# A change to a kernel

A Trainium2 kernel in raw Bass for eight cores. Each change is traced through the code before it is run; then its result is given, and at the end why.

## The inputs

From the reference program:

~~~python
D_MODEL = 2048
BATCH = 1
SEQ = 512
DEPTH = 1
CHUNK = 64
QBLK = 128
N_MIXERS = 3
EPS = 1e-6
MLA_HEADS = 16
MLA_Q_LORA = 512
MLA_KV_LORA = 512
MLA_NOPE = 128
MLA_ROPE = 64
MLA_V = 128
ROPE_THETA = 10000.0
CONV_WIDTH = 3
SSM_D_INNER = 2 * D_MODEL
SSM_HEAD_DIM = 64
SSM_HEADS = SSM_D_INNER // SSM_HEAD_DIM
SSM_GROUPS = 8
SSM_STATE = 128
SSM_CONV = 4
SSM_CONV_DIM = SSM_D_INNER + 2 * SSM_GROUPS * SSM_STATE
SSM_IN_DIM = 2 * SSM_D_INNER + 2 * SSM_GROUPS * SSM_STATE + SSM_HEADS
MLP_HIDDEN = 4 * D_MODEL
N_MLA_LAYERS = len(range(0, DEPTH, N_MIXERS))
N_CONV_LAYERS = len(range(1, DEPTH, N_MIXERS))
N_SSM_LAYERS = len(range(2, DEPTH, N_MIXERS))
kernel_name = "hybrid_mla_shortconv_ssd_trunk"
~~~

The reference program's inputs, by name, type and shape, before any split over the cores:

~~~text
x: float32 [1, 512, 2048]
c: float32 [1, 2048]
positions: int32 [1, 512]
ada_w: float32 [1, 2, 2048, 6144]
ada_b: float32 [1, 2, 6144]
norm_pre: float32 [1, 2, 2048]
norm_post: float32 [1, 2, 2048]
mla_w_down: float32 [1, 2048, 1088]
mla_q_norm: float32 [1, 512]
mla_w_uq: float32 [1, 512, 3072]
mla_kv_norm: float32 [1, 512]
mla_w_ukv: float32 [1, 512, 4096]
mla_w_o: float32 [1, 2048, 2048]
conv_w_in: float32 [0, 2048, 6144]
conv_w: float32 [0, 3, 2048]
conv_w_out: float32 [0, 2048, 2048]
ssm_w_in: float32 [0, 2048, 10304]
ssm_conv_w: float32 [0, 4, 6144]
ssm_conv_b: float32 [0, 6144]
ssm_dt_bias: float32 [0, 64]
ssm_a_log: float32 [0, 64]
ssm_d: float32 [0, 64]
ssm_norm: float32 [0, 4096]
ssm_w_out: float32 [0, 4096, 2048]
mlp_up: float32 [1, 2048, 8192]
mlp_down: float32 [1, 8192, 2048]
~~~

## The kernel

This version passes the check below. Parts that the changes do not touch are left out, as marked.

~~~python
from contextlib import ExitStack
import numpy as np
import concourse.bass as bass
from concourse import mybir
F32 = mybir.dt.float32
F32R = mybir.dt.float32r
I32 = mybir.dt.int32
ALU = mybir.AluOpType
ACT = mybir.ActivationFunctionType
AX_X = mybir.AxisListType.X
P = 128
CORES = 8
D = 2048
KT = D // P
TOK = 512
OWN = TOK // CORES
TT = TOK // P
LORA = 512
LT = LORA // P
HEADS = 16
PAIRS = HEADS // 2
NOPE, ROPE, VDIM = 128, 64, 128
HIDDEN = 4 * D
CH = 512
CHUNKS = HIDDEN // CH
SCALE = float(NOPE + ROPE) ** -0.5
EPS = 1e-6
MASKED = -1.0e30
UNIT = 2048
ACCS = 12
ACC_UNITS = 8
ADA_UNITS = ACCS * ACC_UNITS
GATE1, SHIFT2, SCALE2, GATE2 = (32, 48, 64, 80)
C_BIAS = 0
C_C = C_BIAS + 8 * ACCS
C_PRE = C_C + KT
C_POST = C_PRE + 2 * KT
C_QN = C_POST + 2 * KT
C_FREQ = C_QN + LT
N_PC = C_FREQ + 1
RAW = 14
SPLIT = 3
LATE = 4
PE_ADA = (2, 4)
ADA_BEFORE = [u - sum(v < u for v in PE_ADA) for u in range(ADA_UNITS + 1)]
def mlp_steps():
    steps = [("up", 0)]
    for c in range(1, CHUNKS - 1):
        steps += [("up", c)] + [("dn", c - 1)] * (c < CHUNKS - 2)
    return steps + [("up", CHUNKS - 1)] + [("dn", c) for c in range(CHUNKS - 3, CHUNKS)]
STEPS = mlp_steps()
TURN_IN = {STEPS[s + 1]: c for s, (kind, c) in enumerate(STEPS) if kind == "up" and c}
PARTS_IN = {STEPS[s + 2 if c else 1]: c for s, (kind, c) in enumerate(STEPS) if kind == "up"}
def ada_after(kind, c):
    return 2 if (kind, c) == STEPS[0] or kind == "dn" and c < 5 else 0
def stream_order():
    order, ada = [], iter(range(ADA_UNITS))
    def fill(n):
        order.extend(("ada", next(ada)) for _ in range(n))
    def weights(kind, a, b, every=0):
        for n, i in enumerate(range(a, b)):
            order.append((kind, i))
            if every and n % every == every - 1:
                fill(1)
    for j in range(4):
        fill(9 if j == 3 else 8)
        if j == 0:
            order.append(("rope", 0))
        order.extend((("cq", j), ("ckv", j)))
    fill(5)
    weights("uq", 0, 6, 1)
    weights("uk", 0, 4, 1)
    fill(8)
# ... lines 74 to 89 left out
def is_split(x):
    kind, i = x
    return kind == "up" and i % 4 != 2 or kind == "dn"
ORDER = stream_order()
AT = {x: n for n, x in enumerate(ORDER)}
NUMBER = {x: n for n, x in enumerate(x for x in ORDER if x[0] not in ("ada", "rope"))}
MLP = AT["up", 0]
PAIR_AT = [u for u in range(MLP, len(ORDER) - 1, 2)
           if ORDER[u][0] in ("up", "dn") and ORDER[u + 1] == (ORDER[u][0], ORDER[u][1] + 1) and ORDER[u] != ("dn", 4 * CHUNKS - 2)]
FIRST = {v: u for u in PAIR_AT for v in (u, u + 1)}
def slot_of(u):
    return (u + MLP % 2) % RAW
FULL = {}
for u in range(len(ORDER)):
    first = FIRST.get(u, u)
    FULL[u] = (slot_of(first), sum(1 for v in range(first + 1) if slot_of(v) == slot_of(first) and FIRST.get(v, v) == v))
SPLITS = [x for x in ORDER if is_split(x)]
PART = {x: n for n, x in enumerate(SPLITS)}
EDGE = SPLITS[-1]
HALVED = ORDER[-1]
def trunk(nc, xt, x_own, pos, mask, params, kv_gain, units, out):
    ctx = ExitStack()
    def sb(name, shape, dt=F32):
        return ctx.enter_context(nc.sbuf_tensor(name, shape, dt))
    def sem(name):
        return ctx.enter_context(nc.semaphore(name))
    raw = sb("raw", [P, RAW, UNIT])
    feat = sb("feat", [P, KT, TOK])
    with ExitStack() as attention:
        def early_sb(name, shape):
            return attention.enter_context(nc.sbuf_tensor(name, shape, F32))
        latent = early_sb("latent", [P, 2 * UNIT])
        work_q = early_sb("work_q", [P, 2 * UNIT])
        work_p = early_sb("work_p", [P, 2 * UNIT])
        heads = early_sb("heads", [P, UNIT])
    split = sb("split", [P, SPLIT, 2, UNIT], F32R)
    h2_parts = sb("h2_parts", [P, UNIT], F32R)
    small = sb("small", [P, 1024], F32R)
    cq_t = sb("cq_t", [P, LT, 2, OWN])
    kr = sb("kr", [P, TOK])
    acc = sb("acc", [P, 2, 1024])
    wide = sb("wide", [P, 512])
    mask_u = sb("mask_u", [P, P], F32R)
    ident = sb("ident", [P, P])
    ones = sb("ones", [P, P])
    two_eye = sb("two_eye", [P, OWN])
    fold = sb("fold", [P, P])
    pcol = sb("pcol", [P, N_PC])
    vec = sb("vec", [P, 8 * ACCS])
    gain = sb("gain", [P, 2, KT])
    gcol = sb("gcol", [P, KT])
    csil = sb("csil", [P, 2, KT])
    stat = sb("stat", [P, 64])
    ps = ctx.enter_context(nc.psum_tensor("ps", [P, 8, 512], F32))
    ckv, ckv_t = (latent[:, i * UNIT:(i + 1) * UNIT].rearrange("p (k n) -> p k n", k=4) for i in (0, 1))
    w_rope = work_p[:, 0:UNIT].rearrange("p (k m) -> p k m", k=KT)
    pick = latent[:, 0:2 * OWN].rearrange("p (h q) -> p h q", h=2)
    p_t = work_p[:].rearrange("p (k m) -> p k m", k=TT)
    qp = work_q[:].rearrange("p (k m) -> p k m", k=LT)
    early = work_q[:]
    trig = early[:, 0:1024].rearrange("p (i t) -> p i t", i=2)
    kv_row = early[:, 1024:1536]
    ang, turns, angle = (early[:, 2048 + 512 * i:2560 + 512 * i] for i in range(3))
    pos_row, pos_f = early[0:1, 1536:2048], early[0:1, 3072:3584]
    mask_row = early[0:1, 3584:4096]
    qn = heads[:, 0:1024].rearrange("p (h q) -> p h q", h=HEADS)
    q_rows = heads[:, 0:1024]
    qr = heads[:, 1024:2048].rearrange("p (a m) -> p a m", a=PAIRS)
    h2 = h2_parts[:].rearrange("p (k i q) -> p k i q", k=KT, i=2)
    h2_st = h2_parts[:].rearrange("p (k m) -> p k m", k=KT)
    mask_v = small[:, 0:512]
    cq_mv = cq_t[:].rearrange("p k i q -> p k (i q)")
    hid = small[:].rearrange("p (b k i q) -> p b k i q", b=2, k=4, i=2)
    hid_st = small[:].rearrange("p (b k m) -> p b k m", b=2, k=4)
    area = [feat[:, 4 * i:4 * i + 4, :].rearrange("p k t -> p (k t)") for i in range(4)]
    res, gate = (area[i][0:OWN, :] for i in (1, 3))
    y, lower = area[0][0:OWN, :], area[2][0:OWN, :]
    cq_rows, cq_scrap = area[2][0:OWN, 0:512], area[2][0:OWN, 512:1024]
# ... lines 168 to 175 left out
    sq_ring = acc[:, 1, :].rearrange("p (b t) -> p b t", b=2)
    blocks = [slice(n * 512, (n + 1) * 512) for n in range(4)]
    gate_2 = area[3][:, 0:1024]
    c_wide = area[3][:, 1024:1024 + 2 * LATE * OWN].rearrange("p (r q) -> p r q", q=OWN)
    y_2, lower_2 = area[0][:, 1024:2048], area[2][:, 0:1024]
    res_2 = [area[1][:, 1024 * h:1024 * h + 512] for h in (0, 1)]
    LATE_BANK = 2
    def rows_of(n):
        return slice(0, OWN) if n % 2 == 0 else slice(OWN, P)
    def other_rows_of(n):
        return slice(OWN, P) if n % 2 == 0 else slice(0, OWN)
    def folded(v, n):
        return v[rows_of(n), blocks[n // 2]]
    def parts_of(x):
        slot = PART[x] % SPLIT
        return split[:, slot, 0, :], split[:, slot, 1, :]
    def tiled(v, n):
        return v.rearrange("p (k n) -> p k n", k=n)
    def woven(v, k, h):
        return v.rearrange("p (i k q h) -> p i k q h", i=2, k=4, h=2)[:, :, k, :, h]
    MOVED = ((C_PRE + KT, KT), (C_BIAS + SHIFT2, 2 * KT))
    par_full, kv_full, pos_full, mask_full, own_full = (sem(n) for n in ("par_full", "kv_full", "pos_full", "mask_full", "own_full"))
    x_full = [sem(f"x_full{i}") for i in range(4)]
    raw_full = [sem(f"raw_full{s}") for s in range(RAW)]
    pick_ps, pick_out = sem("pick_ps"), sem("pick_out")
    half_full = [sem(f"half_full{k}") for k in (0, 1)]
    piece_hi, piece_lo = sem("piece_hi"), sem("piece_lo")
    hi_done, lo_done, unit_used, rope_out = sem("hi_done"), sem("lo_done"), sem("unit_used"), sem("rope_out")
    consts, ones_done, dve_own = sem("consts"), sem("ones_done"), sem("dve_own")
    c_exp, ada_step, col_ps, col_done = sem("c_exp"), sem("ada_step"), sem("col_ps"), sem("col_done")
    c_done, pe_ada = sem("c_done"), sem("pe_ada")
    sq_done, sq_ps, rms_sd, rms_inv, xn_done = (sem(n) for n in ("sq_done", "sq_ps", "rms_sd", "rms_inv", "xn_done"))
    h_mod, h_used, ang_done, trig_done, mask_done = (sem(n) for n in ("h_mod", "h_used", "ang_done", "trig_done", "mask_done"))
    cq_sq, cq_sd, cq_inv, cq_out, cqt_ps, cq_done = (sem(n) for n in ("cq_sq", "cq_sd", "cq_inv", "cq_out", "cqt_ps", "cq_done"))
    kv_sq, kv_sd, kv_mul, kvt_ps, kvt_out = (sem(n) for n in ("kv_sq", "kv_sd", "kv_mul", "kvt_ps", "kvt_out"))
    pos_cast, row_ps, pos_used, kv_out = sem("pos_cast"), sem("row_ps"), sem("pos_used"), sem("kv_out")
    kr_done, heads_out, rot_read, qr_done = sem("kr_done"), sem("heads_out"), sem("rot_read"), sem("qr_done")
    qp_ps, qp_out = sem("qp_ps"), sem("qp_out")
    s_ps, nbias, s_exp, p_norm, pt_ps, pt_out = (sem(n) for n in ("s_ps", "nbias", "s_exp", "p_norm", "pt_ps", "pt_out"))
    o_ps, o_out, ao_out = sem("o_ps"), sem("o_out"), sem("ao_out")
    diag_done, gate_ps, gate_out = sem("diag_done"), sem("gate_ps"), sem("gate_out")
    mix_ps, dn_ps, low_out, y_add = sem("mix_ps"), sem("dn_ps"), sem("low_out"), sem("y_add")
    y_sq, y_sum, y_sd, y_gate, y_gate_pool, res_done = (sem(n) for n in ("y_sq", "y_sum", "y_sd", "y_gate", "y_gate_pool", "res_done"))
    r_sq, r_sum, r_sd, xn2_done, h2_ps, h2_mod, h2_hi, h2_lo = (sem(n) for n in (
        "r_sq", "r_sum", "r_sd", "xn2_done", "h2_ps", "h2_mod", "h2_hi", "h2_lo"))
    up_out, ut_ps, relu_done, sqr_done, hid_hi, hid_lo = (sem(n) for n in (
        "up_out", "ut_ps", "relu_done", "sqr_done", "hid_hi", "hid_lo"))
    res_up, sq_fold, c_spread, late_ps = sem("res_up"), sem("sq_fold"), sem("c_spread"), sem("late_ps")
    out_done, out_put = sem("out_done"), sem("out_put")
    def filled(eng, x):
        slot, count = FULL[AT[x]]
        eng.wait_ge(raw_full[slot], 16 * count)
        return raw[:, slot_of(AT[x]), :]
    def used(eng, x):
        eng.wait_ge(unit_used, NUMBER[x] + 1)
    def read(eng, x):
        if x[0] == "ada" and x[1] in PE_ADA:
            eng.wait_ge(pe_ada, PE_ADA.index(x[1]) + 1)
        elif x[0] == "ada":
            eng.wait_ge(ada_step, 2 * ADA_BEFORE[x[1]] + 2)
        elif x[0] == "rope":
            eng.wait_ge(rope_out, 2)
        elif is_split(x):
            eng.wait_ge(lo_done, PART[x] + 1)
        else:
            used(eng, x)
    eps_col = stat[:, 63:64]
    def free_bank(c):
        return 2 + (c - 1) % 2
    def sum_bank(a):
        return 6 if a < 10 else free_bank(GATE2_SUMS + a - 10)
    def gate_bank(n, q):
        return free_bank(GATE2_ROWS + q) if n else 4
    block = ctx.enter_context(nc.Block())
    @block.sync
    def _(sp):
        for i in range(4):
            sp.dma_start(feat[:, 4 * i:4 * i + 4, :], xt[:, 4 * i:4 * i + 4, :]).then_inc(x_full[i], 16)
        for u, x in enumerate(ORDER):
            if u >= RAW:
                read(sp, ORDER[u - RAW])
            if u in PAIR_AT:
                continue
            (kind, i), slot = x, slot_of(u)
            if kind in ("up", "dn"):
                both = units[kind][i - i % 2:i - i % 2 + 2].rearrange("i (q h) n -> (i q) (h n)", h=2)
                src = both[:, i % 2 * UNIT:i % 2 * UNIT + UNIT]
            else:
                src = units[kind][i]
            if x == HALVED:
                for k in (0, 1):
                    half = slice(1024 * k, 1024 * k + 1024)
                    sp.dma_start(raw[:, slot, half], src[:, half]).then_inc(half_full[k], 16)
            elif u in FIRST:
                sp.dma_start(raw[:, slot - 1:slot + 1, :].rearrange("p s n -> p (s n)"), both).then_inc(raw_full[slot - 1], 16)
            else:
                sp.dma_start(raw[:, slot, 0:src.shape[1]], src).then_inc(raw_full[slot], 16)
        for n in (0, 2):
            sp.wait_ge(out_done, n // 2 + 1)
            sp.dma_start(out[:, blocks[n]], folded(y_2, n)).then_inc(out_put, 16)
        sp.wait_ge(out_put, 16 * 4)
    @block.gpsimd
    def _(pool):
        G = nc.gpsimd
        G.memset(pick, 0.0).then_inc(consts, 1)
        pool.wait_ge(consts, 1)
        G.affine_select(out=pick, in_=pick, compare_op=ALU.not_equal, fill=1.0, base=0,
                        pattern=[[-1, 2], [-2, OWN]], channel_multiplier=1).then_inc(consts, 1)
        G.memset(ident[:], 0.0).then_inc(consts, 1)
        G.memset(two_eye[:], 0.0).then_inc(consts, 1)
        G.memset(fold[:], 0.0).then_inc(consts, 1)
        G.memset(mask_u[:].bitcast(F32), 0.0).then_inc(consts, 1)
        G.memset(qr, 0.0).then_inc(consts, 1)
        G.memset(mask_v.bitcast(F32), 0.0).then_inc(consts, 1)
        pool.wait_ge(consts, 8)
        G.affine_select(out=ident[:], in_=ident[:], compare_op=ALU.not_equal, fill=1.0, base=0,
                        pattern=[[-1, P]], channel_multiplier=1).then_inc(consts, 1)
        G.affine_select(out=two_eye[:], in_=two_eye[:], compare_op=ALU.not_equal, fill=1.0, base=0,
                        pattern=[[-1, OWN]], channel_multiplier=1).then_inc(consts, 1)
        G.affine_select(out=fold[:], in_=fold[:], compare_op=ALU.not_equal, fill=1.0, base=0,
                        pattern=[[-1, P]], channel_multiplier=1).then_inc(consts, 1)
        pool.wait_ge(consts, 11)
        G.affine_select(out=two_eye[:], in_=two_eye[:], compare_op=ALU.not_equal, fill=1.0, base=-OWN,
                        pattern=[[-1, OWN]], channel_multiplier=1).then_inc(consts, 1)
        G.affine_select(out=fold[:], in_=fold[:], compare_op=ALU.not_equal, fill=1.0, base=-OWN,
                        pattern=[[-1, P]], channel_multiplier=1).then_inc(consts, 1)
        pool.wait_ge(consts, 13)
        G.affine_select(out=fold[:], in_=fold[:], compare_op=ALU.not_equal, fill=1.0, base=OWN,
                        pattern=[[-1, P]], channel_multiplier=1).then_inc(consts, 1)
        G.memset(mask_u[0:1, :].bitcast(F32), 1.0).then_inc(consts, 1)
        pool.wait_ge(gate_out, 8)
        pool.wait_ge(y_add, 2)
        G.tensor_tensor(lower_2[:, blocks[0]], y_2[:, blocks[0]], gate_2[:, blocks[0]], ALU.mult).then_inc(y_gate_pool, 1)
    @block.scalar
    def _(act):
        A = nc.scalar.activation
        act.dma_start(pcol[:], params).then_inc(par_full, 16)
        act.dma_start(pos_row.bitcast(I32), pos).then_inc(pos_full, 16)
        act.dma_start(kv_row[0:1, :], kv_gain).then_inc(kv_full, 16)
        act.dma_start(mask_row, mask).then_inc(mask_full, 16)
        act.wait_ge(par_full, 16)
        A(csil[:, 1, :], pcol[:, C_C:C_C + KT], ACT.Exp, scale=-1.0).then_inc(c_exp, 1)
        act.wait_ge(row_ps, 2)
        A(kv_row, ps[:, 1, :], ACT.Copy).then_inc(kv_out, 1)
        for k in range(KT):
            if k % 4 == 0:
                act.wait_ge(x_full[k // 4], 16)
            if k >= 2:
                act.wait_ge(sq_ps, k - 1)
            A(sq_ring[:, k % 2, :], feat[:, k, :], ACT.Square).then_inc(sq_done, 1)
        act.wait_ge(sq_ps, KT)
        A(wide[:], ps[:, 7, :], ACT.Sqrt, bias=eps_col, scale=1.0 / D).then_inc(rms_sd, 1)
        src = filled(act, ("rope", 0))[:, 0:1024].rearrange("p (k a e) -> p k a e", k=KT, a=2)
        for d in (0, 1):
            A(w_rope.rearrange("p k (a d e) -> p k a d e", a=2, d=2)[:, :, :, d, :], src, ACT.Copy).then_inc(rope_out, 1)
        act.wait_ge(mask_full, 16)
        act.wait_ge(consts, 15)
        A(mask_v[0:1, :], mask_row, ACT.Copy).then_inc(mask_done, 1)
        for j in range(4):
            for k in range(4 * j, 4 * j + 4):
                act.wait_ge(xn_done, j + 1)
                act.wait_ge(col_done, j + 1)
                A(feat[:, k, :], feat[:, k, :], ACT.Identity, scale=gain[:, 0, k:k + 1],
                  bias=vec[:, 8 * j + k % 4:8 * j + k % 4 + 1]).then_inc(h_mod, 1)
            if j == 0:
                act.wait_ge(ang_done, 1)
                for r in (slice(0, 64), slice(64, 128)):
                    A(trig[r, 0, :], angle[0:64], ACT.Sin).then_inc(trig_done, 1)
                    A(trig[r, 1, :], angle[64:128], ACT.Sin, scale=-1.0 if r.start == 0 else 1.0).then_inc(trig_done, 1)
        used(act, ("cq", 3))
        A(cq_scrap, ps[0:OWN, 5, :], ACT.Square, accum_out=stat[0:OWN, 40:41]).then_inc(cq_sq, 1)
        act.wait_ge(cq_sq, 1)
        A(stat[0:OWN, 41:42], stat[0:OWN, 40:41], ACT.Sqrt, bias=eps_col[0:OWN], scale=1.0 / LORA).then_inc(cq_sd, 1)
        act.wait_ge(cq_inv, 1)
        A(cq_rows, ps[0:OWN, 5, :], ACT.Copy, scale=stat[0:OWN, 42:43]).then_inc(cq_out, 1)
        used(act, ("ckv", 3))
        for t in range(TT):
            A(ckv_t[:, t, :], ps[:, t, :], ACT.Square, accum_out=stat[:, t:t + 1]).then_inc(kv_sq, 1)
        act.wait_ge(kv_sq, TT)
        A(stat[:, 4:8], stat[:, 0:4], ACT.Sqrt, bias=eps_col, scale=1.0 / LORA).then_inc(kv_sd, 1)
        act.wait_ge(h_used, KT)
        act.dma_start(res, x_own).then_inc(own_full, 16)
        def four_heads(bank):
            return ps[:, bank, :].rearrange("p (h i q) -> p h i q", h=4, i=2)
        for i in range(4):
            used(act, ("uq", i))
            A(qn[:, 4 * i:4 * i + 4, :], four_heads((5, 7)[i % 2])[:, :, 0, :], ACT.Copy).then_inc(heads_out, 1)
        for rc in range(LT):
            act.wait_ge(kvt_ps, rc + 1)
            A(ckv_t[:, rc, :], ps[:, rc, :], ACT.Copy).then_inc(kvt_out, 1)
        for h in range(HEADS):
            if h % 4 == 3:
                used(act, ("uk", h // 4))
            else:
                act.wait_ge(qp_ps, h - h // 4 + 1)
            A(qp[:, :, h * OWN:(h + 1) * OWN], four_heads((5, 7)[h % 2])[:, :, h % 2, :], ACT.Copy).then_inc(qp_out, 1)
        def exps(p):
            act.wait_ge(nbias, p + 1)
            if p >= 2:
                act.wait_ge(pt_ps, p - 1)
            b = p % 2
            A(prob[:, b, :], ps[:, b, :], ACT.Exp, bias=stat[:, 12 + b:13 + b], scale=SCALE,
              accum_out=stat[:, 14 + b:15 + b]).then_inc(s_exp, 1)
        def turned(p):
            act.wait_ge(pt_ps, p + 1)
            A(p_t[:, :, p * P:(p + 1) * P], ps[:, 2 + p % 2, :].rearrange("p (k m) -> p k m", k=TT), ACT.Copy).then_inc(pt_out, 1)
        def weighted(g):
            for b in (0, 1):
                act.wait_ge(o_ps, 2 * g + b + 1)
                A(qp[:, 2 * b:2 * b + 2, 256 * g:256 * g + 256], ps[:, 4 + b, :].rearrange("p (k m) -> p k m", k=2),
                  ACT.Copy).then_inc(o_out, 1)
        def values(g):
            used(act, ("uv", g))
            v = four_heads(7)
            to = qn[:, 4 * g:4 * g + 4, :].rearrange("p (a b) q -> p a b q", b=2)
            for b in (0, 1):
                op_ = A(to[:, :, b, :], v.rearrange("p (a b) i q -> p a b i q", b=2)[:, :, b, b, :], ACT.Copy)
                op_.then_inc(ao_out, 1)
        def gate_rows(n, q):
            act.wait_ge(gate_ps, 4 * n + q + 1)
            if n == 0:
                A(gate[:, blocks[q]], ps[0:OWN, gate_bank(0, q), :], ACT.Copy).then_inc(gate_out, 1)
            else:
                A(folded(gate_2, q), ps[rows_of(q), gate_bank(1, q), :], ACT.Copy).then_inc(gate_out, 1)
        exps(0)
        exps(1)
# ... lines 402 to 425 left out
        def hi(x):
            n = PART[x]
            src = filled(act, x)
            used(act, SPLITS[n - SPLIT] if n >= SPLIT else ("uv", 3))
            A(parts_of(x)[0], src, ACT.Copy).then_inc(hi_done, 1)
        def mean_square():
            for n in range(4):
                if n < 3:
                    act.wait_ge(mix_ps, n + 1)
                else:
                    used(act, ("wo", HEADS - 1))
                if n:
                    act.wait_ge(y_sq, n)
                A(wide[0:OWN, :], ps[0:OWN, n, :], ACT.Square, accum_out=stat[0:OWN, 24 + n:25 + n]).then_inc(y_sq, 1)
            act.wait_ge(y_sum, 1)
            A(stat[0:OWN, 29:30], stat[0:OWN, 28:29], ACT.Sqrt, bias=eps_col[0:OWN], scale=1.0 / D).then_inc(y_sd, 1)
        mean_square()
        hi(("up", 0))
        for n in range(4):
            act.wait_ge(res_done, n + 1)
            A(x2n[:, blocks[n]], res[:, blocks[n]], ACT.Square, accum_out=stat[0:OWN, 44 + n:45 + n]).then_inc(r_sq, 1)
        act.wait_ge(r_sum, 1)
        A(stat[0:OWN, 49:50], stat[0:OWN, 48:49], ACT.Sqrt, bias=eps_col[0:OWN], scale=1.0 / D).then_inc(r_sd, 1)
        hi(("up", 1))
        for g in (0, 1):
            act.wait_ge(h2_mod, g + 1)
            A(h2[:, 8 * g:8 * g + 8, 0, :], h2_f[:, 8 * g:8 * g + 8, :], ACT.Copy).then_inc(h2_hi, 1)
        hi(("up", 3))
        def hidden_out(c):
            b = c % 2
            used(act, ("up", 4 * c + 3))
            if c >= 2:
                act.wait_ge(ut_ps, c - 1)
            A(up_rows[:, b, :], ps[:, 2 + b, :], ACT.Copy).then_inc(up_out, 1)
        def hidden_hi(c):
            b = c % 2
            act.wait_ge(ut_ps, c + 1)
            if c >= 2:
                act.wait_ge(sqr_done, c - 1)
            A(relu[:, b, :], ps[:, b, 0:256], ACT.Relu).then_inc(relu_done, 1)
            act.wait_ge(relu_done, c + 1)
            if c >= 2:
                used(act, ("dn", 4 * (c - 2) + 3))
            A(hid[:, b, :, 0, :], relu[:, b, :].rearrange("p (k q) -> p k q", k=4), ACT.Square).then_inc(hid_hi, 1)
        def piece_hi_of(x, n):
            src = filled(act, x)
            used(act, SPLITS[PART[x] - SPLIT])
            A(parts_of(x)[0][:, blocks[n]], src[:, blocks[n]], ACT.Copy).then_inc(piece_hi, 1)
        hidden_out(0)
        for step in STEPS[1:]:
# ... lines 476 to 489 left out
            if kind == "dn" and 0 <= c + 3 - GATE2_ROWS < 2:
                h = c + 3 - GATE2_ROWS
                A(res_2[h][OWN:P], res[:, blocks[2 * h + 1]], ACT.Copy).then_inc(res_up, 1)
        for n in range(4):
            act.wait_ge(dn_ps, n + 1)
            A(folded(lower_2, n), ps[other_rows_of(n), 4 + n, :], ACT.Copy).then_inc(low_out, 1)
        for h in (0, 1):
            act.wait_ge(y_add, 2 * h + 2)
            A(wide[:], y_2[:, blocks[h]], ACT.Square, accum_out=stat[:, 32 + h:33 + h]).then_inc(y_sq, 1)
            if h == 0:
                act.wait_ge(y_sq, 5)
        act.wait_ge(sq_fold, 1)
        A(stat[:, 37:38], ps[:, 0, 0:1], ACT.Sqrt, bias=eps_col, scale=1.0 / D).then_inc(y_sd, 1)
        for n in (1, 3):
            act.wait_ge(out_done, n // 2 + 1)
            act.dma_start(out[:, blocks[n]], folded(y_2, n)).then_inc(out_put, 16)
    @block.vector
    def _(dve):
        own = [0]
        V = nc.vector
        def link(op_):
            own[0] += 1
            op_.then_inc(dve_own, 1)
            dve.wait_ge(dve_own, own[0])
# ... lines 514 to 519 left out
        link(V.reciprocal(csil[:, 0, :], csil[:, 1, :]))
        V.tensor_tensor(csil[:, 0, :], pcol[:, C_C:C_C + KT], csil[:, 0, :], ALU.mult).then_inc(c_done, 1)
        dve.wait_ge(c_done, 1)
        done = [0]
        def ada(n):
            for u in range(done[0], done[0] + n):
                if u in PE_ADA:
                    continue
                a, i = divmod(u, ACC_UNITS)
                src = filled(dve, ("ada", u)).rearrange("p (k n) -> p k n", k=2)
                for k in (0, 1):
                    row, to = 2 * i + k, acc[:, a % 2, :]
                    if row == 0 and a == ACCS - 1:
                        dve.wait_ge(col_ps, a - 1)
                        link(V.tensor_tensor(tiled(to, 8), ident[:].unsqueeze(1).broadcast_to([P, 8, P]),
                                             pcol[:, C_BIAS + 8 * a:C_BIAS + 8 * a + 8].unsqueeze(2).broadcast_to([P, 8, P]),
                                             ALU.mult))
                    if row == 0 and a < ACCS - 1:
                        if a == 1:
                            dve.wait_ge(sq_ps, KT)
                        if a >= 2:
                            dve.wait_ge(col_ps, a - 1)
                        op_ = V.tensor_scalar(to, src[:, k], csil[:, 0, 0:1], None, ALU.mult)
                    else:
                        dve.wait_ge(ada_step, 2 * ADA_BEFORE[u] + k)
                        op_ = V.scalar_tensor_tensor(out=to, in0=src[:, k], scalar=csil[:, 0, row:row + 1], in1=to,
                                                     op0=ALU.mult, op1=ALU.add)
                    op_.then_inc(ada_step, 1)
            done[0] += n
        def columns(a):
            dve.wait_ge(col_ps, a + 1)
            cols = slice(8 * a, 8 * a + 8)
            link(V.tensor_tensor(vec[:, cols], ps[:, sum_bank(a), 0:8], pcol[:, cols], ALU.add))
            if a < 4:
                k = slice(4 * a, 4 * a + 4)
                op_ = V.scalar_tensor_tensor(out=gain[:, 0, k], in0=vec[:, 8 * a + 4:8 * a + 8], scalar=1.0,
                                             in1=pcol[:, C_PRE + 4 * a:C_PRE + 4 * a + 4], op0=ALU.add, op1=ALU.mult)
            else:
                op_ = V.tensor_copy(stat[:, 52:53], vec[:, 8 * a:8 * a + 1])
            op_.then_inc(col_done, 1)
        turn, magic, edge = 6.283185307179586, 12582912.0, 3.1415925
        c1, c2 = 6.28125, 0.0019350051879882812
        def angles():
            dve.wait_ge(row_ps, 1)
            V.tensor_scalar(ang, ps[:, 0, :], pcol[:, C_FREQ:C_FREQ + 1], None, ALU.mult).then_inc(pos_used, 1)
            dve.wait_ge(pos_used, 1)
        def reduced():
            cos, sin = slice(0, 64), slice(64, 128)
            V.tensor_scalar(turns[sin], ang[sin], 1.0 / turn, None, ALU.mult)
            link(V.tensor_scalar(turns[cos], ang[cos], 1.0 / turn, 0.25, ALU.mult, ALU.add))
            link(V.tensor_scalar(turns, turns, magic, None, ALU.add))
            link(V.tensor_scalar(turns, turns, -magic, None, ALU.add))
            for n, c in enumerate((c1, c2, turn - c1 - c2)):
                link(V.scalar_tensor_tensor(out=angle, in0=turns, scalar=-c, in1=angle if n else ang,
                                            op0=ALU.mult, op1=ALU.add))
            link(V.tensor_scalar(angle[cos], angle[cos], 0.25 * turn, None, ALU.add))
            V.tensor_scalar(angle, angle, edge, -edge, ALU.min, ALU.max).then_inc(ang_done, 1)
        def normed(j):
            four = feat[:, 4 * j:4 * j + 4, :]
            V.tensor_tensor(four, four, wide[:].unsqueeze(1).broadcast_to([P, 4, TOK]), ALU.mult).then_inc(xn_done, 1)
        angles()
        reduced()
        dve.wait_ge(pick_ps, 1)
        for first, n in MOVED:
            V.tensor_copy(pcol[:, first:first + n], ps[:, 2, first:first + n]).then_inc(pick_out, 1)
        ada(2)
        dve.wait_ge(rms_sd, 1)
        V.reciprocal(wide[:], wide[:]).then_inc(rms_inv, 1)
        ada(2)
        dve.wait_ge(rms_inv, 1)
        normed(0)
        ada(4)
        columns(0)
        for j in (1, 2, 3):
            normed(j)
            ada(8)
            columns(j)
        ada(6)
        dve.wait_ge(cq_sd, 1)
        V.reciprocal(stat[0:OWN, 42:43], stat[0:OWN, 41:42]).then_inc(cq_inv, 1)
        dve.wait_ge(cqt_ps, 1)
        V.tensor_tensor(cq_t[:], ps[:, 7, 0:256].rearrange("p (k q) -> p k q", k=LT).unsqueeze(2).broadcast_to([P, LT, 2, OWN]),
                        pcol[:, C_QN:C_QN + LT].unsqueeze(2).unsqueeze(3).broadcast_to([P, LT, 2, OWN]), ALU.mult).then_inc(cq_done, 1)
        dve.wait_ge(kv_sd, 1)
        link(V.reciprocal(stat[:, 8:12], stat[:, 4:8]))
        dve.wait_ge(kv_out, 1)
        for t in range(TT):
            V.scalar_tensor_tensor(out=ckv[:, t, :], in0=ps[:, t, :], scalar=stat[:, 8 + t:9 + t], in1=kv_row,
# ... lines 608 to 616 left out
        for i in (4, 5):
            used(dve, ("uq", i))
            v = ps[:, (5, 7)[i % 2], :].rearrange("p (a i q) -> p a i q", a=4, i=2)[:, :, 0, :]
            a = slice(4 * (i - 4), 4 * (i - 3))
# ... lines 621 to 625 left out
        dve.wait_ge(rot_read, 2)
        dve.wait_ge(pick_out, len(MOVED))
        dve.wait_ge(consts, 15)
        for r in range(4):
            rows, cols = slice(32 * r, 32 * r + 32), slice(OWN * (r % 2), OWN * (r % 2) + OWN)
# ... lines 631 to 633 left out
        def soft(p):
            b = p % 2
            dve.wait_ge(s_ps, p + 1)
            link(V.reduce_max(stat[:, 16 + b:17 + b], ps[:, b, :], AX_X))
            V.tensor_scalar(stat[:, 12 + b:13 + b], stat[:, 16 + b:17 + b], -SCALE, None, ALU.mult).then_inc(nbias, 1)
            dve.wait_ge(s_exp, p + 1)
            link(V.reciprocal(stat[:, 18 + b:19 + b], stat[:, 14 + b:15 + b]))
            V.tensor_scalar(prob[:, b, :], prob[:, b, :], stat[:, 18 + b:19 + b], None, ALU.mult).then_inc(p_norm, 1)
        def diagonals(n, q):
            if 4 * n + q:
                dve.wait_ge(gate_ps, 4 * n + q)
            V.tensor_tensor(wide[:].rearrange("p (k m) -> p k m", k=4), ident[:].unsqueeze(1).broadcast_to([P, 4, P]),
                            gcol[:, 4 * q:4 * q + 4].unsqueeze(2).broadcast_to([P, 4, P]), ALU.mult).then_inc(diag_done, 1)
        def gate_columns(n, vector):
            link(V.tensor_tensor(gcol[:], vec[:, vector:vector + KT], pcol[:, C_POST + n * KT:C_POST + (n + 1) * KT], ALU.mult))
        soft(0)
        ada(1)
# ... lines 651 to 668 left out
        columns(7)
        ada(3)
        for q in range(1, 4):
            diagonals(0, q)
            ada(1)
        columns(8)
        V.scalar_tensor_tensor(out=gain[:, 1, 0:8], in0=vec[:, SCALE2:SCALE2 + 8], scalar=1.0,
                               in1=pcol[:, C_PRE + KT:C_PRE + KT + 8], op0=ALU.add, op1=ALU.mult)
        ada(80 - done[0])
        for n in range(4):
            dve.wait_ge(y_sq, n + 1)
            dve.wait_ge(gate_out, n + 1)
            V.tensor_tensor(y[:, blocks[n]], ps[0:OWN, n, :], gate[:, blocks[n]], ALU.mult).then_inc(y_gate, 1)
        dve.wait_ge(y_sq, 4)
        V.reduce_sum(stat[0:OWN, 28:29], stat[0:OWN, 24:28], AX_X).then_inc(y_sum, 1)
        dve.wait_ge(y_sd, 1)
        link(V.reciprocal(stat[0:OWN, 30:31], stat[0:OWN, 29:30]))
        y_inv = stat[0:OWN, 30:31]
        dve.wait_ge(own_full, 16)
        dve.wait_ge(y_gate, 4)
        for n in range(4):
            V.scalar_tensor_tensor(out=res[:, blocks[n]], in0=y[:, blocks[n]], scalar=y_inv, in1=res[:, blocks[n]],
                                   op0=ALU.mult, op1=ALU.add).then_inc(res_done, 1)
        columns(9)
        V.scalar_tensor_tensor(out=gain[:, 1, 8:16], in0=vec[:, SCALE2 + 8:SCALE2 + 16], scalar=1.0,
                               in1=pcol[:, C_PRE + KT + 8:C_PRE + 2 * KT], op0=ALU.add, op1=ALU.mult)
        dve.wait_ge(r_sq, 4)
        V.reduce_sum(stat[0:OWN, 48:49], stat[0:OWN, 44:48], AX_X).then_inc(r_sum, 1)
        dve.wait_ge(r_sd, 1)
        link(V.reciprocal(stat[0:OWN, 50:51], stat[0:OWN, 49:50]))
        for n in range(4):
            V.tensor_scalar(x2n.rearrange("t (a h k i q) -> t a i k q h", a=2, h=2, k=4, i=2)[:, n // 2, n % 2],
                            res[:, blocks[n]].rearrange("t (k q h) -> t k q h", k=4, h=2), stat[0:OWN, 50:51], None,
                            ALU.mult).then_inc(xn2_done, 1)
        def lo(x):
            src = filled(dve, x)
            dve.wait_ge(hi_done, PART[x] + 1)
            high, low = parts_of(x)
            V.tensor_tensor(low, src, high.bitcast(F32), ALU.subtract).then_inc(lo_done, 1)
        lo(("up", 0))
        dve.wait_ge(res_done, 4)
# ... lines 710 to 722 left out
        def hidden_lo(c):
            b = c % 2
            dve.wait_ge(relu_done, c + 1)
            if c >= 2:
                used(dve, ("dn", 4 * (c - 2) + 3))
            v = relu[:, b, :].rearrange("p (k q) -> p k q", k=4)
            V.tensor_tensor(square[:, b], v, v, ALU.mult).then_inc(sqr_done, 1)
            dve.wait_ge(sqr_done, c + 1)
            dve.wait_ge(hid_hi, c + 1)
            V.tensor_tensor(hid[:, b, :, 1, :], square[:, b], hid[:, b, :, 0, :].bitcast(F32), ALU.subtract).then_inc(hid_lo, 1)
        def piece_lo_of(x, n):
            src = filled(dve, x)
            dve.wait_ge(piece_hi, n + 1)
            high, low = (v[:, blocks[n]] for v in parts_of(x))
            V.tensor_tensor(low, src[:, blocks[n]], high.bitcast(F32), ALU.subtract).then_inc(piece_lo, 1)
        for step in STEPS[1:]:
            kind, c = step
# ... lines 740 to 762 left out
        dve.wait_ge(gate_out, 8)
        V.tensor_tensor(lower_2[:, blocks[1]], y_2[:, blocks[1]], gate_2[:, blocks[1]], ALU.mult).then_inc(y_gate, 1)
        dve.wait_ge(y_sd, 2)
        link(V.reciprocal(stat[:, 38:39], stat[:, 37:38]))
        dve.wait_ge(y_gate_pool, 1)
        dve.wait_ge(res_up, 2)
        V.scalar_tensor_tensor(out=y_2[:, blocks[0]], in0=lower_2[:, blocks[0]], scalar=stat[:, 38:39], in1=res_2[0],
                               op0=ALU.mult, op1=ALU.add).then_inc(out_done, 1)
        dve.wait_ge(y_gate, 5)
        dve.wait_ge(late_ps, 1)
        link(V.scalar_tensor_tensor(out=lower_2[:, blocks[1]], in0=lower_2[:, blocks[1]], scalar=stat[:, 38:39],
                                    in1=ps[:, LATE_BANK, :], op0=ALU.mult, op1=ALU.mult))
        V.tensor_tensor(y_2[:, blocks[1]], lower_2[:, blocks[1]], res_2[1], ALU.add).then_inc(out_done, 1)
    @block.tensor
    def _(pe):
        M = nc.tensor.matmul
        def col_sum(a):
            pe.wait_ge(ada_step, 2 * ADA_BEFORE[ACC_UNITS * (a + 1)])
            if a:
                pe.wait_ge(col_done, a)
            for i in range(8):
                if 8 * a in range(SHIFT2, GATE2):
                    for r in (0, 1):
                        op_ = M(ps[OWN * r:OWN * r + OWN, sum_bank(a), i:i + 1], woven(acc[:, a % 2, :], i % 4, i // 4)[:, r, :],
                                ones[:, 0:1], start=True, stop=True)
                else:
                    op_ = M(ps[:, sum_bank(a), i:i + 1], acc[:, a % 2, i * P:(i + 1) * P], ones[:, 0:1],
                            start=a > 0, stop=a > 0 or i == 7)
            op_.then_inc(col_ps, 1)
        def unit_sum(u):
            src = filled(pe, ("ada", u)).rearrange("p (k n) -> p k n", k=2)
            for k in (0, 1):
                row = 2 * (u % ACC_UNITS) + k
                for i in range(8):
                    op_ = M(ps[:, sum_bank(0), i:i + 1], src[:, k, i * P:(i + 1) * P], csil[:, 0, row:row + 1],
                            start=u == PE_ADA[0] and row % 2 == 0 and i == 0, stop=False)
            op_.then_inc(pe_ada, 1)
        pe.wait_ge(ones_done, 1)
        pe.wait_ge(pos_cast, 1)
        M(ps[:, 0, :], ones[0:1, :], pos_f, start=True, stop=True).then_inc(row_ps, 1)
        pe.wait_ge(kv_full, 16)
        M(ps[:, 1, :], ones[0:1, :], kv_row[0:1, :], start=True, stop=True).then_inc(row_ps, 1)
        for k in range(KT):
            pe.wait_ge(sq_done, k + 1)
            M(ps[:, 7, :], ones[:], sq_ring[:, k % 2, :], start=k == 0, stop=k == KT - 1).then_inc(sq_ps, 1)
        pe.wait_ge(par_full, 16)
        pe.wait_ge(consts, 2)
        for first, n in MOVED:
            to, src = (v.rearrange("p (m i k) -> p m i k", i=2, k=4) for v in (ps[:, 2, first:first + n], pcol[:, first:first + n]))
            for h in (0, 1):
                for i in (0, 1):
                    op_ = M(to[OWN * i:OWN * i + OWN, :, h, :], pick[:, h, :], src[:, :, i, :], start=True, stop=True)
        op_.then_inc(pick_ps, 1)
        pe.wait_ge(c_done, 1)
        for u in PE_ADA:
            unit_sum(u)
        pe.wait_ge(pos_used, 1)
        pe.wait_ge(kv_out, 1)
        pe.wait_ge(pick_out, len(MOVED))
        for j in range(4):
            col_sum(j)
            w_q = tiled(filled(pe, ("cq", j)), 4)
            w_kv = tiled(filled(pe, ("ckv", j)), 4)
            for i in range(4):
                k = 4 * j + i
                first, last = k == 0, k == KT - 1
                pe.wait_ge(h_mod, k + 1)
                op_ = M(ps[0:OWN, 5, :], feat[:, k, 0:OWN], w_q[:, i, :], start=first, stop=last)
                if i == 3:
                    op_.then_inc(unit_used, 1)
                for t in range(TT):
                    op_ = M(ps[:, t, :], feat[:, k, t * P:(t + 1) * P], w_kv[:, i, :], start=first, stop=last)
                if i == 3:
                    op_.then_inc(unit_used, 1)
                if k == 0:
                    pe.wait_ge(rope_out, 2)
                M(ps[:, 4, :], w_rope[:, k, :], feat[:, k, :], start=first, stop=last).then_inc(h_used, 1)
        pe.wait_ge(cq_out, 1)
        pe.wait_ge(consts, 15)
        for rc in range(LT):
            op_ = nc.tensor.transpose(ps[:, 7, rc * OWN:(rc + 1) * OWN], cq_rows[:, rc * P:(rc + 1) * P], ident[0:OWN, 0:OWN])
        op_.then_inc(cqt_ps, 1)
        pe.wait_ge(cq_done, 1)
        for i in range(6):
            w = tiled(filled(pe, ("uq", i)), LT)
            if i >= 2:
                pe.wait_ge(heads_out, i - 1)
# ... lines 850 to 854 left out
            if i == 3:
                pe.wait_ge(kv_mul, TT)
                for rc in range(LT):
                    for t in range(TT):
                        op_ = nc.tensor.transpose(ps[:, rc, t * P:(t + 1) * P], ckv[:, t, rc * P:(rc + 1) * P], ident[:])
                    op_.then_inc(kvt_ps, 1)
        col_sum(4)
        for h in range(HEADS):
            i, n = divmod(h, 4)
            w = tiled(filled(pe, ("uk", i)), 4)
            pe.wait_ge(heads_out, i + 1)
            if h < 2:
# ... lines 867 to 870 left out
            for rc in range(LT):
                op_ = M(ps[:, (5, 7)[h % 2], rc * P:(rc + 1) * P], w[:, n, rc * P:(rc + 1) * P], q_rows[:, c:c + P],
                        start=True, stop=True)
            op_.then_inc(unit_used if n == 3 else qp_ps, 1)
        def scores(p):
            pe.wait_ge(qp_out, 2 * p + 2)
# ... lines 877 to 888 left out
        def turn(p):
            pe.wait_ge(p_norm, p + 1)
            if p >= 2:
                pe.wait_ge(pt_out, p - 1)
            for k in range(TT):
                op_ = nc.tensor.transpose(ps[:, 2 + p % 2, k * P:(k + 1) * P], prob[:, p % 2, k * P:(k + 1) * P], ident[:])
            op_.then_inc(pt_ps, 1)
        def weigh(g):
            pe.wait_ge(pt_out, 2 * g + 2)
            if g == 0:
                pe.wait_ge(qp_out, HEADS)
            else:
                pe.wait_ge(o_out, 2 * g)
            for rc in range(LT):
                o = ps[:, 4 + rc // 2, (rc % 2) * 256:(rc % 2) * 256 + 256]
                for k in range(TT):
                    op_ = M(o, ckv[:, k, rc * P:(rc + 1) * P], p_t[:, k, 256 * g:256 * g + 256], start=k == 0, stop=k == TT - 1)
                if rc % 2:
                    op_.then_inc(o_ps, 1)
        def values(g):
            w = tiled(filled(pe, ("uv", g)), LT)
            pe.wait_ge(o_out, 2 * g + 2)
            if g:
                pe.wait_ge(ao_out, 2 * g)
            for n in range(4):
                c = (4 * g + n - n % 2) * OWN
                for rc in range(LT):
                    op_ = M(ps[:, 7, n * P:(n + 1) * P], w[:, rc, n * P:(n + 1) * P], qp[:, rc, c:c + P],
                            start=rc == 0, stop=rc == LT - 1)
            op_.then_inc(unit_used, 1)
        def gate_spread(n, q):
            pe.wait_ge(diag_done, 4 * n + q + 1)
            if 4 * n + q:
                pe.wait_ge(gate_out, 4 * n + q)
            if n == 0:
                M(ps[0:OWN, gate_bank(0, q), :], ones[:, 0:OWN], wide[:], start=True, stop=True).then_inc(gate_ps, 1)
            else:
                M(ps[:, gate_bank(1, q), :], ones[:], wide[:], start=True, stop=True).then_inc(gate_ps, 1)
        def mix(h):
            w = filled(pe, ("wo", h))
            if h % 4 == 0:
                pe.wait_ge(ao_out, 2 * (h // 4) + 2)
            if h == 0:
                pe.wait_ge(s_exp, PAIRS)
                pe.wait_ge(pt_out, PAIRS)
            for n in range(4):
                op_ = M(ps[0:OWN, n, :], qn[:, h, :], w[:, blocks[n]], start=h == 0, stop=h == HEADS - 1)
                if h == HEADS - 1 and n < 3:
                    op_.then_inc(mix_ps, 1)
            op_.then_inc(unit_used, 1)
# ... lines 939 to 976 left out
        for g in (0, 1):
            for k in range(8 * g, 8 * g + 8):
                op_ = nc.tensor.transpose(ps[:, g, (k % 8) * OWN:(k % 8 + 1) * OWN], x2n[:, k * P:(k + 1) * P], ident[0:OWN, 0:OWN])
            op_.then_inc(h2_ps, 1)
        def split_product(o, st, x, cols, first, last):
            high, low = parts_of(x)
            M(o, st, low[:, cols], start=first, stop=False)
            return M(o, st, high[:, cols], start=False, stop=last)
# ... lines 985 to 1001 left out
        def hidden(c):
            pe.wait_ge(up_out, c + 1)
            if c == 0:
                pe.wait_ge(h2_lo, 2)
            if c >= 2:
                pe.wait_ge(relu_done, c - 1)
            wave = up_rows[:, c % 2, :].rearrange("p (a q h) -> p a q h", a=2, h=2)
            for k in range(4):
                op_ = M(ps[:, c % 2, k * OWN:(k + 1) * OWN], wave[:, k // 2, :, k % 2], two_eye[:], start=True, stop=True)
            op_.then_inc(ut_ps, 1)
# ... lines 1012 to 1079 left out
KINDS = {"ada": ADA_UNITS, "rope": 1, "ckv": 4, "cq": 4, "uq": 6, "uk": 4, "uv": 4, "wo": 16, "up": 4 * CHUNKS, "dn": 4 * CHUNKS}
def build_program(bacc):
    nc = bacc.Bacc("TRN2", target_bir_lowering=False, num_devices=CORES, dynamic_dma_scratch_size=1024)
    def inp(name, shape, dt=F32):
        return nc.dram_tensor(name, shape, dt, kind="ExternalInput").ap()
    xt, x_own = inp("xt", (P, KT, TOK)), inp("x_own", (OWN, D))
    pos, mask = inp("pos", (1, TOK), I32), inp("mask", (1, TOK))
    params, kv_gain = inp("params", (P, N_PC)), inp("kv_gain", (1, LORA))
    units = {kind: inp(f"w_{kind}", (n, P, 1024 if kind == "rope" else UNIT)) for kind, n in KINDS.items()}
    out = nc.dram_tensor("out", (OWN, D), F32, kind="ExternalOutput").ap()
    trunk(nc, xt, x_own, pos, mask, params, kv_gain, units, out)
    return nc
def tiles(w, n):
    rows, cols = w.shape
    return np.ascontiguousarray(w.reshape(rows // (n * P), n, P, cols).transpose(0, 2, 1, 3).reshape(-1, P, n * cols))
def as_columns(v):
    return v.reshape(-1, P).T
def kernel(x, c, positions, ada_w, ada_b, norm_pre, norm_post, mla_w_down, mla_q_norm, mla_w_uq, mla_kv_norm,
# ... lines 1098 to 1104 left out
    def ada_cols(w):
        first, second = w[0], w[1]
        sets = [np.concatenate([first[..., 512 * j:512 * j + 512], first[..., D + 512 * j:D + 512 * j + 512]], -1) for j in range(4)]
        for v in (first[..., 2 * D:], second[..., 0:D], second[..., D:2 * D], second[..., 2 * D:]):
            sets += [v[..., 0:1024], v[..., 1024:2048]]
        return sets
# ... lines 1111 to 1113 left out
    uq = np.concatenate([by_head[..., :NOPE].reshape(LORA, -1), rotary.reshape(LORA, -1)], 1)
# ... lines 1115 to 1117 left out
    def by_columns(w, n, cols):
        return np.concatenate([tiles(w[:, i:i + cols], n) for i in range(0, w.shape[1], cols)])
# ... lines 1120 to 1133 left out
    shared["params"] = np.ascontiguousarray(np.concatenate(
        [as_columns(v) for v in ada_cols(ada_b[0])]
        + [as_columns(v) for v in (c[0], norm_pre[0], norm_post[0], mla_q_norm[0])]
        + [np.tile(freq, 4).reshape(P, 1)], 1))
    in_maps = []
    for core in range(CORES):
# ... lines 1140 to 1151 left out
~~~

## The check

Each version is built for the chip and then run in the instruction-level simulator with its race detector on. The run must end, and the outputs must be finite and agree with the reference within bounds. A version can fail by a data race, a semaphore race, a deadlock, NaN or inf, wrong values, a read of memory that it has not written, or a refusal by the build. The simulator fills memory that was never written with NaN and refuses most reads of bytes that still belong to an earlier tile.

## Change 1, to the kernel above

~~~diff
--- before.py
+++ after.py
@@ -41,6 +41,7 @@
 RAW = 14
 SPLIT = 3
 LATE = 4
+FLYING = 3
 PE_ADA = (2, 4)
 ADA_BEFORE = [u - sum(v < u for v in PE_ADA) for u in range(ADA_UNITS + 1)]
 def mlp_steps():
@@ -142,6 +143,7 @@
     stat = sb("stat", [P, 64])
     ps = ctx.enter_context(nc.psum_tensor("ps", [P, 8, 512], F32))
     ckv, ckv_t = (latent[:, i * UNIT:(i + 1) * UNIT].rearrange("p (k n) -> p k n", k=4) for i in (0, 1))
+    own_rows = work_p[0:OWN, UNIT:2 * UNIT]
     w_rope = work_p[:, 0:UNIT].rearrange("p (k m) -> p k m", k=KT)
     pick = latent[:, 0:2 * OWN].rearrange("p (h q) -> p h q", h=2)
     p_t = work_p[:].rearrange("p (k m) -> p k m", k=TT)
@@ -197,6 +199,7 @@
     par_full, kv_full, pos_full, mask_full, own_full = (sem(n) for n in ("par_full", "kv_full", "pos_full", "mask_full", "own_full"))
     x_full = [sem(f"x_full{i}") for i in range(4)]
     raw_full = [sem(f"raw_full{s}") for s in range(RAW)]
+    own_ps, own_out = sem("own_ps"), sem("own_out")
     pick_ps, pick_out = sem("pick_ps"), sem("pick_out")
     half_full = [sem(f"half_full{k}") for k in (0, 1)]
     piece_hi, piece_lo = sem("piece_hi"), sem("piece_lo")
@@ -256,6 +259,8 @@
                 read(sp, ORDER[u - RAW])
             if u in PAIR_AT:
                 continue
+            if u >= AT["uq", 0]:
+                filled(sp, ORDER[u - (2 * FLYING if u in FIRST else FLYING)])
             (kind, i), slot = x, slot_of(u)
             if kind in ("up", "dn"):
                 both = units[kind][i - i % 2:i - i % 2 + 2].rearrange("i (q h) n -> (i q) (h n)", h=2)
@@ -325,6 +330,9 @@
             A(sq_ring[:, k % 2, :], feat[:, k, :], ACT.Square).then_inc(sq_done, 1)
         act.wait_ge(sq_ps, KT)
         A(wide[:], ps[:, 7, :], ACT.Sqrt, bias=eps_col, scale=1.0 / D).then_inc(rms_sd, 1)
+        for n in range(4):
+            act.wait_ge(own_ps, n + 1)
+            A(own_rows[:, blocks[n]], ps[0:OWN, 2 + n, :], ACT.Copy).then_inc(own_out, 1)
         src = filled(act, ("rope", 0))[:, 0:1024].rearrange("p (k a e) -> p k a e", k=KT, a=2)
         for d in (0, 1):
             A(w_rope.rearrange("p k (a d e) -> p k a d e", a=2, d=2)[:, :, :, d, :], src, ACT.Copy).then_inc(rope_out, 1)
@@ -354,7 +362,8 @@
         act.wait_ge(kv_sq, TT)
         A(stat[:, 4:8], stat[:, 0:4], ACT.Sqrt, bias=eps_col, scale=1.0 / LORA).then_inc(kv_sd, 1)
         act.wait_ge(h_used, KT)
-        act.dma_start(res, x_own).then_inc(own_full, 16)
+        for n in range(4):
+            A(res[:, blocks[n]], own_rows[:, blocks[n]], ACT.Copy).then_inc(own_full, 1)
         def four_heads(bank):
             return ps[:, bank, :].rearrange("p (h i q) -> p h i q", h=4, i=2)
         for i in range(4):
@@ -576,12 +585,13 @@
             V.tensor_scalar(angle, angle, edge, -edge, ALU.min, ALU.max).then_inc(ang_done, 1)
         def normed(j):
             four = feat[:, 4 * j:4 * j + 4, :]
+            dve.wait_ge(own_ps, j + 1)
             V.tensor_tensor(four, four, wide[:].unsqueeze(1).broadcast_to([P, 4, TOK]), ALU.mult).then_inc(xn_done, 1)
         angles()
         reduced()
         dve.wait_ge(pick_ps, 1)
         for first, n in MOVED:
-            V.tensor_copy(pcol[:, first:first + n], ps[:, 2, first:first + n]).then_inc(pick_out, 1)
+            V.tensor_copy(pcol[:, first:first + n], ps[:, 6, first:first + n]).then_inc(pick_out, 1)
         ada(2)
         dve.wait_ge(rms_sd, 1)
         V.reciprocal(wide[:], wide[:]).then_inc(rms_inv, 1)
@@ -684,7 +694,7 @@
         dve.wait_ge(y_sd, 1)
         link(V.reciprocal(stat[0:OWN, 30:31], stat[0:OWN, 29:30]))
         y_inv = stat[0:OWN, 30:31]
-        dve.wait_ge(own_full, 16)
+        dve.wait_ge(own_full, 4)
         dve.wait_ge(y_gate, 4)
         for n in range(4):
             V.scalar_tensor_tensor(out=res[:, blocks[n]], in0=y[:, blocks[n]], scalar=y_inv, in1=res[:, blocks[n]],
@@ -805,10 +815,14 @@
         for k in range(KT):
             pe.wait_ge(sq_done, k + 1)
             M(ps[:, 7, :], ones[:], sq_ring[:, k % 2, :], start=k == 0, stop=k == KT - 1).then_inc(sq_ps, 1)
+        pe.wait_ge(consts, 15)
+        for k in range(KT):
+            op_ = nc.tensor.transpose(ps[0:OWN, 2 + k // 4, k % 4 * P:(k % 4 + 1) * P], feat[:, k, 0:OWN], ident[:])
+            if k % 4 == 3:
+                op_.then_inc(own_ps, 1)
         pe.wait_ge(par_full, 16)
-        pe.wait_ge(consts, 2)
         for first, n in MOVED:
-            to, src = (v.rearrange("p (m i k) -> p m i k", i=2, k=4) for v in (ps[:, 2, first:first + n], pcol[:, first:first + n]))
+            to, src = (v.rearrange("p (m i k) -> p m i k", i=2, k=4) for v in (ps[:, 6, first:first + n], pcol[:, first:first + n]))
             for h in (0, 1):
                 for i in (0, 1):
                     op_ = M(to[OWN * i:OWN * i + OWN, :, h, :], pick[:, h, :], src[:, :, i, :], start=True, stop=True)
@@ -818,6 +832,7 @@
             unit_sum(u)
         pe.wait_ge(pos_used, 1)
         pe.wait_ge(kv_out, 1)
+        pe.wait_ge(own_out, 4)
         pe.wait_ge(pick_out, len(MOVED))
         for j in range(4):
             col_sum(j)
~~~

### Trace

1. The hunks in the diff's order.
 - `FLYING = 3` is a new constant.
 - `own_rows = work_p[0:OWN, UNIT:2 * UNIT]` is a [64, 2048] view of the upper half of `work_p`.
 - `own_ps` and `own_out` are two new semaphores.
 - SP: from `AT["uq", 0]` on, each load first waits on the unit 3 (or 6, in a pair) back.
 - ACT: four copies of PSUM banks 2 to 5, partitions 0 to 63, go into `own_rows`, each incrementing `own_out`.
 - ACT: the `res` DMA becomes four copies from `own_rows`, each adding 1 to `own_full`.
 - DVE: `normed(j)` waits `own_ps >= j + 1`. The MOVED copies read bank 6 instead of bank 2. The `own_full` wait falls from 16 to 4.
 - PE: waits `consts` 15 (was 2), makes 16 transposes into banks 2 to 5, then the MOVED matmuls into bank 6, and waits `own_out` 4 before the j loop.

2. SP throttle. Can SP wait on a load that it has not issued? For a single unit u, the target is u-3. If u-3 is the first of a pair, that pair is issued at u-2, which is still before u. For the second of a pair, the target is u-6. If that is a pair's first, its DMA went out at u-5. `FULL` maps both members of a pair to the first's slot and count, and the DMA increments `raw_full[slot - 1]`, that same slot. `HALVED` is the last entry and is never a target. Each target DMA is already issued and needs nothing further, so SP advances. The slot's next increment can come only from a later SP load, so the wait has one meaning.

3. Values of the new `res`. The transpose of `feat[:, k, 0:OWN]` lands at `ps[0:OWN, 2 + k // 4, k % 4 * P:...]`. k=0 goes to bank 2 columns 0 to 127, k=7 to bank 3 columns 384 to 511, k=15 to bank 5 columns 384 to 511. Bank 2+n therefore holds features 512n to 512n+511, and the copy goes to `blocks[n]`. Feature k*128+p matches `as_columns`, and tokens 0 to 63 are the ones that `cq` projects (`feat[:, k, 0:OWN]`). The host lines for `xt` and `x_own` are left out, but the rows of `cq` and `res` must name the same tokens for the old code to add them.

4. Is `feat` still raw x when transposed? PE has waited `sq_done` 16, which ACT reaches after all four `x_full` waits. The in-place writer is `normed(j)`, now behind `own_ps >= j + 1`; transposes k=4j to 4j+3 are done by then, as `own_ps` rides on k%4==3 and matmuls complete in order. ACT's modulation follows `xn_done`. That holds.

5. `ident` readiness: the Pool increments count 2, then 6 more to 8, 3 to 11, 2 to 13, then `fold` and the `mask_u` row make 15. `pe.wait_ge(consts, 15)` covers `ident` and `pick`. None of those Pool instructions waits on another engine.

6. `own_rows` on ACT is written and then read by ACT. Queue order alone would not make this safe, but `pe.wait_ge(own_out, 4)` precedes the j loop, the loop increments `h_used`, and ACT waits `h_used` 16 before the `res` copies. The chain closes it. `w_rope` uses only `work_p[:, 0:UNIT]`; `p_t` comes later, on ACT. `res` overwrites feat tiles 4 to 7 after all 16 `h_used` increments.

7. Banks 2 to 5: ACT reads bank 2+n after `own_ps` n+1 while PE proceeds to the next bank, a different one. The j loop's writes to banks 0 to 5 stand behind `own_out` 4. No conflict in these four.

8. Deadlock through the new waits? ACT waits `own_ps` before `rope_out`; PE needs `rope_out` only inside the j loop, after the transposes. DVE waits `pick_ps` before `ada(2)`; PE's path there needs `sq_done`, `consts`, `par_full`, and ACT needs only `x_full`, `sq_ps` and `row_ps` by then. No cycle.

9. Bank 6. Who else uses it? `sum_bank(a)` is 6 for a < 10, so `unit_sum` writes `ps[:, 6, 0:8]`. MOVED writes columns 128 to 143 and 48 to 79, so bytes are disjoint. The `start` of u=2 clears bits only, and MOVED issues before it, so the values and the accumulation into `col_sum(0)` survive.

10. Order in time on bank 6. PE runs `op_.then_inc(pick_ps, 1)`, `pe.wait_ge(c_done, 1)`, `unit_sum(2)`, `unit_sum(4)`, and only later `pe.wait_ge(pick_out, len(MOVED))`. DVE runs `dve.wait_ge(pick_ps, 1)` and then two `tensor_copy` reads of `ps[:, 6, ...]`. Does anything hold `unit_sum` until those reads finish? `c_done` was set by DVE before `angles()`, so it is long met. The other wait, `filled(pe, ("ada", u))`, needs a load that SP issues in the first 14 units, which depends on no DVE step. Nothing orders the reads against the matmul writes.

11. Does disjointness of columns save it? The Trainium skill's PSUM page states that a TensorE write and a VectorE read of one bank and quadrant collide even at disjoint columns. Both span all 128 partitions, so every quadrant is shared. Formerly the copies read bank 2 and `unit_sum` wrote bank 6, so the late `pick_out` wait sufficed. The surrounding code keeps engines apart by bank: DVE's `y` product waits `y_sq` n+1 before reading the bank that ACT squares.

12. Timing. DVE probably waits at `pick_ps` by then, so its copies start just as PE reaches `unit_sum(2)`. If ada 2 or 4 arrives late, the accesses may not overlap, but they remain unordered.

13. Remaining: `own_full` gets 4 increments and its printed wait is 4. Operands are legal: fp32 transposes into PSUM, ACT reading PSUM, partitions starting at 0. Lines left out may alias buffers and decide nothing here.

14. Weighing: the only fault found is the unordered bank 6 pair, DVE's MOVED reads against PE's `unit_sum` writes. The forecast is a race reported as a PSUM bank conflict; the doubt is whether the detector works by bank or by bytes.

Verdict before the run: it fails with a data race (chance of passing: 20 in 100).

### Result

The version failed with a data race.

~~~text
PsumBankConflict: PSUM bank conflict (core 0): DVE READ(ps) and the earlier PE WRITE(ps) both use PSUM bank 6, partitions 0-31, and nothing orders them: the earlier instruction is PE instruction #52 and engine DVE is only synchronized with PE instructions through #42.
Prior Instruction I-2739 :  PE Matmult out=[dt.float32@ps_set+3073:[[4096, 128], [1, 1]]] in=[dt.float32@csil_set+5:[[32, 128], [1, 1]], dt.float32@raw_set+7296:[[28672, 128], [1, 128]]] start_tensor_calc=False stop_tensor_calc=False tile_size=(128, 128) tile_position=(0, 0) 
Current Instruction I-1527 : DVE TensorCopy wait:S[pick_ps]>=1 out=[dt.float32@pcol_set+128:[[181, 128], [1, 16]]] in=[dt.float32@ps_set+3200:[[4096, 128], [1, 16]]]  update:S[pick_out]++1
~~~

## Trying a fix

Steps 9 to 11 found it. PE WRITE #52 is `unit_sum(2)` at `csil_set+5`, bank 6 column 1. DVE READ `ps_set+3200` is the first MOVED copy, column 128, ordered only through #42, the `pick_ps` matmul. PE must pass `pick_out` before `unit_sum`.

~~~diff
--- before.py
+++ after.py
@@ -829,4 +829,5 @@
         op_.then_inc(pick_ps, 1)
         pe.wait_ge(c_done, 1)
+        pe.wait_ge(pick_out, len(MOVED))
         for u in PE_ADA:
             unit_sum(u)
@@ -834,5 +835,4 @@
         pe.wait_ge(kv_out, 1)
         pe.wait_ge(own_out, 4)
-        pe.wait_ge(pick_out, len(MOVED))
         for j in range(4):
             col_sum(j)
~~~

Both DVE copies out of bank 6 now finish before PE's first `unit_sum` matmul, and the j loop still stands behind the same count. DVE reaches the copies after `row_ps` and `pick_ps`, both raised earlier on PE, so no cycle arises. The `start` of unit 2 clears the bits that the MOVED matmuls set. The remaining risk is a fault hidden behind this one, in the left-out users of `work_p` or in the SP throttle. Chance of passing: 88 in 100.

The patched version passed the check.

The pass confirms the order on bank 6 and that the added wait closes no cycle; the patched version was not run on a chip. The patch cures the fault and keeps the whole change. It gives up the overlap of `unit_sum` with `reduced()` and the MOVED copies on DVE. Moving the `unit_sum` loop behind the old `pick_out` wait would also do, with more waits ahead of it. `FLYING` was not tested alone.

## Why change 1 failed

The rule is that of the Trainium skill's PSUM page: a TensorE write and a VectorE read of one bank and quadrant need an order between them, even at disjoint columns. In the passing kernel the copies read bank 2, which `unit_sum` never touches, and `pick_out` held PE before its next bank 2 write.

The same page measures the overlapping pair as `PSUM_COLLISION` with wrong reads, so the conflict would matter on a chip too. That overlap in this kernel: not run.

The trace in hindsight. Steps 9 to 11 decided it, and they hold. One detail is false: step 8 says that ACT needs only `x_full`, `sq_ps` and `row_ps`, but ACT also waits for `par_full`; a DMA raises that count. The step's list for PE also leaves out the waits for `ones_done`, `pos_cast` and `kv_full` at its start, which the change does not touch. No cycle follows and the verdict stands. The doubt in step 14, whether the detector goes by bank or by bytes, is settled by the message: by bank and partitions. The host layout of `xt` and `x_own` in step 3 rested on left-out lines, and step 13's aliasing remark too; the pass of the patched version is consistent with both.

To carry over. When a change moves a PSUM temporary into another bank, list every write, transposes included, that the tensor engine issues between the increment that releases the reader and the wait for that reader; any into the same bank and quadrant that nothing else orders against the read is a conflict, even at other columns.
